# A change to a kernel

A Trainium2 kernel in Tile for eight cores. Each change is traced through the code before it is run; then its result is given, and at the end why.

## The inputs

From the reference program:

~~~python
D_MODEL = 1024
BATCH = 1
SEQ = 256
DEPTH = 2
N_META = 16
Q_BLOCK = 128
N_BRANCH = 4
BRANCH_WIDTH = 512
A_HEADS = 4
A_HEAD_DIM = 64
A_V_DIM = 2 * A_HEAD_DIM
B_HEADS = 4
B_KEY_DIM = 64
B_VAL_DIM = 128
B_GATE_RANK = 16
B_GATE_TAU = 16.0
B_CHUNK = 64
C_HEADS = 4
C_Q_RANK = 256
C_KV_RANK = 128
C_NOPE_DIM = 128
C_ROPE_DIM = 64
C_V_DIM = 128
ROPE_THETA = 10000.0
D_Q_HEADS = 8
D_KV_HEADS = 2
D_HEAD_DIM = 64
WINDOW = 128
N_BUCKETS = 32
MAX_DISTANCE = 128
N_BIAS_COLS = 2 * A_HEADS + D_Q_HEADS
D_FF = 2816
CONV_WIDTH = 3
NORM_EPS = 1e-6
NEG_INF = -1e30
IN_WIDTHS = (
    A_HEADS * 2 * A_HEAD_DIM,
    A_HEADS * 2 * A_HEAD_DIM,
    A_HEADS * A_V_DIM,
    B_HEADS * B_KEY_DIM,
    B_HEADS * B_KEY_DIM,
    B_HEADS * B_VAL_DIM,
    B_HEADS * B_VAL_DIM,
    2 * B_GATE_RANK,
    C_Q_RANK,
    C_KV_RANK,
    C_ROPE_DIM,
    D_Q_HEADS * D_HEAD_DIM,
    D_KV_HEADS * D_HEAD_DIM,
    D_KV_HEADS * D_HEAD_DIM,
    N_BRANCH * D_MODEL,
)
~~~

The reference program's inputs, by name, type and shape, before any split over the cores:

~~~text
x: bfloat16 [1, 256, 1024]
meta_tokens: bfloat16 [16, 1024]
rel_bias_table: bfloat16 [32, 16]
norm_mix_pre: bfloat16 [2, 1024]
norm_mix_post: bfloat16 [2, 1024]
norm_ffn_pre: bfloat16 [2, 1024]
norm_ffn_post: bfloat16 [2, 1024]
w_in: bfloat16 [2, 1024, 8416]
diff_lambda: bfloat16 [2, 4, 64]
diff_subln: bfloat16 [2, 128]
gla_gate_up: bfloat16 [2, 2, 16, 256]
gla_gate_bias: bfloat16 [2, 2, 256]
gla_norm: bfloat16 [2, 128]
mla_q_norm: bfloat16 [2, 256]
mla_w_q_up: bfloat16 [2, 256, 768]
mla_kv_norm: bfloat16 [2, 128]
mla_w_kv_up: bfloat16 [2, 128, 1024]
swa_sinks: bfloat16 [2, 8]
w_branch: bfloat16 [2, 4, 512, 1024]
w_out: bfloat16 [2, 1024, 1024]
ffn_w_up: bfloat16 [2, 1024, 5632]
ffn_conv_w: bfloat16 [2, 3, 5632]
ffn_conv_b: bfloat16 [2, 5632]
ffn_w_down: bfloat16 [2, 2816, 1024]
~~~

## The kernel

This version passes the check below. Parts that the changes do not touch are left out, as marked.

~~~python
import math
from contextlib import nullcontext
import ml_dtypes
import numpy as np
from concourse import mybir
import concourse.bass as bass
A = mybir.ActivationFunctionType
O = mybir.AluOpType
AX = mybir.AxisListType
BF = mybir.dt.bfloat16
F32 = mybir.dt.float32
ALL = [list(range(8))]
T = 272
EPS = 1e-6
NEG = -1e30
CAP = math.exp(44.0)
# ... lines 17 to 19 left out
KCH = [(0, 128), (128, 128), (256, 16)]
# ... lines 21 to 31 left out
    ).astype(np.int32)
    large = np.minimum(large, half - 1)
    return ret + np.where(n < max_exact, n, large)
def _onehots():
    out = np.zeros((33, 544), np.float32)
    for j in range(543):
        rel = j - 271
        out[int(_bucket(np.array(rel))), j] = 1.0
        if abs(rel) > 128:
            out[32, j] = 1.0
    return out
def _rope_table():
    inv = 10000.0 ** (-np.arange(32, dtype=np.float32) / 32)
    ang = np.arange(T, dtype=np.float32)[None, :] * inv[:, None]
    c, s = np.cos(ang), np.sin(ang)
    return np.concatenate([c, c, c, c, -s, s, -s, s], 0).astype(np.float32).reshape(2, 128, T)
def _const_mats():
    ident = np.eye(128, dtype=np.float32)
    anti = ident[::-1]
    sel = np.zeros((128, 4, 34), np.float32)
    sel[0:34, 0] = np.eye(34)
    sel[16:34, 1, 16:34] = np.eye(18)
    sel[0:16, 3, 0:16] = np.eye(16)
    return np.concatenate([ident, anti, sel.reshape(128, 136)], 1).astype(ml_dtypes.bfloat16)
R_NORM = {"norm_mix_pre": 0, "norm_mix_post": 16, "norm_ffn_pre": 32, "norm_ffn_post": 48}
# ... lines 57 to 63 stand in the diff
def kernel(tc, ins, outs):
    nc = tc.nc
    V, S, G, PE = nc.vector, nc.scalar, nc.gpsimd, nc.tensor
    pid = nc.partition_id()
    with (
        tc.sbuf_pool(name="const", bufs=1) as kp,
        tc.sbuf_pool(name="wts", bufs=1) as wp,
        tc.sbuf_pool(name="act", bufs=1) as ap_,
        tc.psum_pool(name="ps", bufs=1) as pp,
    ):
        _Kernel(tc, ins, outs, nc, V, S, G, PE, pid, kp, wp, ap_, pp).run()
class _Kernel:
    def __init__(self, tc, ins, outs, nc, V, S, G, PE, pid, kp, wp, sp, pp):
        self.__dict__.update(locals())
        self.t1 = pid < 4
    def mm(self, shape=(128, T), dt=F32):
        return self.pp.tile(list(shape), dt, name="mm", tag="mm", bufs=4)
    def w2(self):
# ... lines 82 to 92 stand in the diff
            self.tc.add_manual_dep(d.ins, self.gate_inst, SYNC)
        return d
    def table(self, name):
        self.tc.keep_in_program_order(self.S.preload_act_table_set(name))
    def ld(self, out, in_, eng=None, **kw):
        return (eng or self.nc.sync).dma_start(out=out, in_=in_, **kw)
    def warm(self, p, n):
        for _ in range(n):
# ... lines 101 to 109 stand in the diff
        V, G, PE, S = self.V, self.G, self.PE, self.S
        ins, pid = self.ins, self.pid
        act = nc.scalar
        rows = kp.tile([128, 128], BF, name="rows")
        V.memset(rows[:], 0.0)
        mats = kp.tile([128, 392], BF, name="mats")
        self.ld(mats[:], nc.inline_tensor(_const_mats(), name="cmats")[:, :], eng=act)
        chunks = lambda t: t[:, :].rearrange("l (c p) -> (l c) p", p=128)
        self.ld(rows[0:16, :], chunks(ins["norm_mix_pre"]), eng=act)
        self.raw = kp.tile([32, 16], BF, name="tabraw")
        self.ld(self.raw[:], ins["rel_bias_table"][:, :], eng=act)
        self.oh = kp.tile([33, 544], BF, name="oh")
        self.ld(self.oh[:], nc.inline_tensor(_onehots().astype(ml_dtypes.bfloat16), name="onehots")[:, :], eng=act)
        hrow = kp.tile([34, 1024], BF, name="hrow")
        first = pid < 1
        row = nc.s_assert_within(
            (pid + first) * 34 - 16, 18, 222, skip_runtime_bounds_check_because="pid + first lies in 1..7"
        )
        self.ld(hrow[16:34, :], ins["x"][0, bass.ds(pid * 34, 18), :])
        self.ld(hrow[0:16, :], ins["x"][0, bass.ds(row, 16), :])
        mrow = kp.tile([16, 1024], BF, name="mrow")
        self.ld(mrow[:], ins["meta_tokens"][:, :])
        self.ident = mats[:, 0:128]
        self.anti = mats[:, 128:256]
        self.ones = kp.tile([128, T], BF, name="ones")
# ... lines 135 to 137 left out
        pt = self.mm((128, 128), BF)
# ... lines 139 to 141 left out
        ph = self.mm((128, 8, 34))
        sel = mats[:, 256:392]
        for c in range(8):
            PE.matmul(
                ph[:, c, :], lhsT=hrow[:, 128 * c : 128 * c + 128], rhs=sel[0:34, bass.ds(first * 34, 34)],
                start=(c == 0), stop=False,
            )
            PE.matmul(
                ph[:, c, :], lhsT=mrow[:, 128 * c : 128 * c + 128], rhs=sel[0:16, bass.ds(first * 34 + 68, 34)],
# ... lines 151 to 155 left out
        nc, kp, ins, pid = self.nc, self.kp, self.ins, self.pid
# ... lines 157 to 178 left out
    def bias_values(self):
        nc, kp = self.nc, self.kp
        V, G, PE, S = self.V, self.G, self.PE, self.S
        ins, pid = self.ins, self.pid
# ... lines 183 to 192 left out
        for s in range(2):
            p = self.mm((4, 272))
# ... lines 195 to 198 left out
    def bias_tables(self):
        nc, kp = self.nc, self.kp
        V, G, PE, S = self.V, self.G, self.PE, self.S
        ins, pid = self.ins, self.pid
        scr, skall = self.scr, self.skall
        pr = self.mm((128, 10), BF)
        PE.transpose(pr[:], self.rows2[:], self.ident[0:10, 0:10])
        V.tensor_copy(self.vec[:, R_QN : R_QN + 10], pr[:])
        pt = self.mm((128, 2), BF)
# ... lines 208 to 211 left out
        V.tensor_copy(sk[:], skall[:, :, bass.ds(pid * 2, 2)])
        self.sink = kp.tile([128, 2, 5], F32, name="sink")
        V.memset(self.sink[:], 0.0)
        for b in range(2):
            V.tensor_copy(self.sink[:, :, 2 * b : 2 * b + 2], sk[:, :, b : b + 1].broadcast_to([128, 2, 2]))
            V.tensor_copy(self.sink[32 * b : 32 * b + 32, :, 4], sk[32 * b : 32 * b + 32, :, b])
        self.nsink = kp.tile([128, 2, 5], F32, name="nsink")
        V.tensor_scalar(self.nsink[:], self.sink[:], -1.0, None, O.mult)
        self.sel3 = kp.tile([64, 16], BF, name="sel3")
        for b in range(2):
            V.tensor_copy(
                self.sel3[32 * b : 32 * b + 32, :], self.ident[32 * b : 32 * b + 32, 32 * b + 16 : 32 * b + 32]
            )
        self.Bs = bs = kp.tile([128, 2, 3, T], BF, name="bs")
        def toep(out, row, off, dims):
            b = scr[row, off : off + 1]
            self.ld(out, bass.AP(b.tensor, b.offset, dims))
        for st in range(2):
            toep(bs[:, st, 0:2, 16:T], 2 * st + 1, 32, [[1, 128], [128, 2], [1, 256]])
            toep(bs[:, st, 0:2, 0:16], 2 * st, 16, [[1, 128], [128, 2], [1, 16]])
        toep(bs[0:32, :, 2, 16:T], 1, 16, [[1, 32], [1088, 2], [1, 256]])
        toep(bs[0:32, :, 2, 0:16], 0, 0, [[1, 32], [1088, 2], [1, 16]])
    def late_constants(self):
        nc, kp = self.nc, self.kp
        V, G, PE, S = self.V, self.G, self.PE, self.S
# ... lines 237 to 249 stand in the diff
        V.tensor_reduce(ls[:], pr[:], AX.X, O.add)
        S.activation(ls[:], ls[:], A.Exp)
        self.nlam = kp.tile([128, 2], F32, name="nlam")
        V.tensor_tensor(self.nlam[:], ls[:, :, 1], ls[:, :, 0], O.subtract)
        self.gsub = kp.tile([128, 2], F32, name="gsub")
        self.lam5 = kp.tile([128, 2, 5], F32, name="lam5")
        V.memset(self.lam5[:], 1.0)
        for l in range(2):
            li = 0.8 - 0.6 * math.exp(-0.3 * l)
            V.tensor_scalar(self.nlam[:, l : l + 1], self.nlam[:, l : l + 1], -li, None, O.add)
            V.tensor_copy(self.lam5[:, l, 2:4], self.nlam[:, l : l + 1].broadcast_to([128, 2]))
            V.tensor_copy(self.lam5[32:64, l, 4:5], self.nlam[32:64, l : l + 1])
            V.tensor_scalar(self.gsub[:, l : l + 1], self.vec[:, R_SUB + l : R_SUB + l + 1], 1.0 - li, None, O.mult)
    def late_rows(self):
        nc, kp = self.nc, self.kp
        ins, pid = self.ins, self.pid
        rows3 = self.rows3
        for n, r in R_NORM.items():
            if r:
                self.ld_after(rows3[r - 16 : r, :], ins[n][:, :].rearrange("l (c p) -> (l c) p", p=128))
        self.rowsb = rows = kp.tile([8, 2, 352], BF, name="rowsb")
        cw, cb = ins["ffn_conv_w"], ins["ffn_conv_b"]
        o = pid * 352
        self.ld_after(
            rows[0:6], cw[:, :, :].rearrange("l j (g n) -> (l j) g n", g=2)[:, :, bass.ds(o, 352)],
        )
        self.ld_after(rows[6:8], cb[:, :].rearrange("l (g n) -> l g n", g=2)[:, :, bass.ds(o, 352)])
    def conv_constants(self):
        nc, kp = self.nc, self.kp
        V, G, PE, S = self.V, self.G, self.PE, self.S
        ins, pid = self.ins, self.pid
        rows = self.rowsb
        pt = self.mm((128, 64), BF)
        PE.transpose(pt[:], self.rows3[:], self.ident[0:64, 0:64])
        V.tensor_copy(self.vec[:, 16:64], pt[:, 0:48])
        pt = self.mm((128, 8, 8), BF)
        for gv in range(2):
            for i, (f0, n) in enumerate(FCH):
# ... lines 288 to 292 left out
    def weights_attn(self, l):
        wp, ins, pid, ld = self.wp, self.ins, self.pid, self.ld_after
# ... lines 295 to 297 left out
        W = {}
# ... lines 299 to 302 left out
        W["qk0"] = t("w_qk0", 256)
        W["v"] = t("w_v", 192)
        W["lat"] = t("w_lat", 512)
        W["bd"] = t("w_bd", 288)
        a, b, v = W["qk0"], W["bd"], W["v"]
        ld(W["lat"][:, :, 0:448], cols(3104, 448), eng=self.nc.scalar if l == 0 else None)
# ... lines 309 to 311 left out
        self.swap(W["lat"], 384, 448)
        return W
    def swap(self, t, a, b):
        self.G.tensor_copy(t[:, :, b : b + 32], t[:, :, a + 32 : a + 64])
        self.G.tensor_copy(t[:, :, b + 32 : b + 64], t[:, :, a : a + 32])
    def weights_attn2(self, l, W):
        wp, ins, pid, ld = self.wp, self.ins, self.pid, self.ld_after
# ... lines 319 to 321 left out
        b, v = W["bd"], W["v"]
# ... lines 323 to 339 left out
        self.G.memset(W["gu"][:], 0.0)
# ... lines 341 to 343 left out
    def prep_qu(self, W):
        self.swap(W["qu"], 128, 256)
        self.swap(W["qu"], 128, 320)
        self.G.tensor_copy(W["qu"][:, :, 192:256], W["qu"][:, :, 128:192])
    def weights_gate(self, l, W, e):
        if e == 0:
            W["gate"] = self.wp.tile([128, 8, 2, 256], BF, name="w_gate", tag="w_gate")
        self.ld_after(
            W["gate"][:, :, e, :],
# ... lines 353 to 364 left out
                    "n (h p) d -> p (n h) d", p=128
                ),
            )
    def weights_rest(self, l, W):
        wp, ins, pid, ld = self.wp, self.ins, self.pid, self.ld_after
        W["out"] = wp.tile([128, 8, 1024], BF, name="w_out", tag="w_out")
        for i in range(2):
            ld(
                W["out"][:, 4 * i : 4 * i + 4, :],
                ins["w_out"][l, 512 * i : 512 * i + 512, :].rearrange("(c p) n -> p c n", p=128),
            )
    def weights_up(self, l, W, gv):
        if gv == 0:
            W["up"] = self.wp.tile([128, 8, 2, 352], BF, name="w_up", tag="w_up")
        self.ld_after(
            W["up"][:, :, gv, :],
            self.ins["ffn_w_up"][l, :, bass.ds(self.pid * 352 + 2816 * gv, 352)].rearrange("(c p) n -> p c n", p=128),
        )
    def weights_down(self, l, W):
        wp, ins, pid, ld = self.wp, self.ins, self.pid, self.ld_after
        W["dn"] = wp.tile([128, 3, 1024], BF, name="w_dn", tag="w_dn")
        ld(W["dn"][:, 0:2, :], ins["ffn_w_down"][l, bass.ds(pid * 352, 256), :].rearrange("(c p) n -> p c n", p=128))
        ld(W["dn"][0:96, 2, :], ins["ffn_w_down"][l, bass.ds(pid * 352 + 256, 96), :])
    def allgather(self, name, src, f):
        o = self.st(name, [128, 8, f])
# ... lines 390 to 403 stand in the diff
        self.S.activation(r[0:rows], ss, A.Ln, bias=self.eps[0:rows], scale=1.0 / n)
        self.S.activation(r[0:rows], r[0:rows], A.Exp, scale=-0.5)
        return r
    def token_rstd(self, name, src):
        sq = self.st("tok_sq", [128, 8, 34])
        self.S.activation(sq[:], src, A.Square)
        ss = self.mm((128, 34))
        for c in range(8):
            self.PE.matmul(ss[:], lhsT=self.ones[:, 0:128], rhs=sq[:, c, :], start=(c == 0), stop=(c == 7))
        return self.rstd(name, ss[:], 1024, 34)
    def gain(self, name, l):
        r = R_NORM[name] + 8 * l
        return self.vec[:, r : r + 8].unsqueeze(2).broadcast_to([128, 8, 34])
    def prenorm_gather(self, gname, l):
        V = self.V
        hg = self.st("hg", [128, 8, 34], F32)
        V.tensor_tensor(hg[:], self.h[:], self.gain(gname, l), O.mult)
        r = self.token_rstd("rs_pre", self.h[:])
        return self.emit_u(hg, r, True)
    def emit_u(self, hg, r, split):
        V = self.V
        rb = r[:].unsqueeze(1).broadcast_to([128, 8, 34])
        u = self.st("u_own", [128, 2, 8, 34])
        self.u_first = V.tensor_tensor(u[:, 0], hg[:], rb, O.mult).ins
        if split:
            V.tensor_tensor(hg[:], hg[:], rb, O.mult)
            self.u_last = V.tensor_tensor(u[:, 1], hg[:], u[:, 0], O.subtract).ins
            self.u_own = u
        return self.allgather("u_all", u[:, 0].rearrange("p c t -> p (c t)"), T)
# ... lines 433 to 442 left out
    def residual(self, f, scale, gname, l, next_g, next_l, split=False):
        V, S = self.V, self.S
        sq = self.st("tok_sq", [128, 8, 34])
        S.activation(sq[:], f[:], A.Square, scale=scale)
        s3 = self.mm((128, 2, 34))
        if next_g:
            self.sums(s3[:, 1], self.hsq, True, False)
        self.sums(s3[:, 0], sq, next_g is None, True)
        r = self.rstd("rs_post", s3[:, 0], 1024, 34)
        rb = r[:].unsqueeze(1).broadcast_to([128, 8, 34])
        fg = self.st("fg", [128, 8, 34], F32)
        V.scalar_tensor_tensor(fg[:], f[:], scale, self.gain(gname, l), O.mult, O.mult)
        u = None
        if next_g:
            fh = self.st("fh", [128, 8, 34])
            V.tensor_tensor(fh[:], fg[:], self.h[:], O.mult)
            fsq = self.st("fsq", [128, 8, 34])
            S.activation(fsq[:], fg[:], A.Square)
            s4 = self.mm((128, 2, 34))
            self.sums(s4[:, 0], fh, True, False)
            self.sums(s4[:, 1], fsq, False, True)
            hg = self.st("hg", [128, 8, 34], F32)
            V.tensor_tensor(hg[:], fg[:], self.gain(next_g, next_l), O.mult)
            t = self.st("s_next", [128, 34], F32)
            V.tensor_tensor(t[:], r[:], s4[:, 1], O.mult)
            V.scalar_tensor_tensor(t[:], s4[:, 0], 2.0, t[:], O.mult, O.add)
            V.tensor_tensor(t[:], t[:], r[:], O.mult)
            V.tensor_tensor(t[:], t[:], s3[:, 1], O.add)
            r2 = self.rstd("rs_pre", t[:], 1024, 34)
            V.tensor_tensor(hg[:], hg[:], rb, O.mult)
            V.tensor_tensor(hg[:], hg[:], self.hg0[:], O.add)
            u = self.emit_u(hg, r2, split)
        with self.tc.issue_after(self.u_first) if next_g else nullcontext():
# ... lines 476 to 493 stand in the diff
        sq = self.st("lat_sq", [128, 3, 34])
        S.activation(sq[:], lf[:, 0:3, :], A.Square)
        ss = self.mm((128, 2, 34))
# ... lines 497 to 502 stand in the diff
        S.activation(r[:], r[:], A.Exp, scale=-0.5)
        out = self.st("lat_out", [128, 7, 34])
        kt = self.st("lat_kt", [64, 2, 34], F32)
        V.tensor_tensor(kt[:, 0], lf[0:64, 3], self.rope_own[:, 0], O.mult)
        sw = self.st("lat_sw", [64, 34], F32)
        V.tensor_copy(sw[:], lf[64:128, 3])
        V.tensor_tensor(kt[:, 1], sw[:], self.rope_own[:, 1], O.mult)
        V.tensor_tensor(kt[:, 0], kt[:, 0], kt[:, 1], O.add)
        V.tensor_copy(out[0:64, 3], kt[:, 0])
        V.tensor_tensor(out[64:128, 3], kt[:, 0], out[0:64, 3], O.subtract)
        gv = [R_QN + 2 * l, R_QN + 2 * l + 1, R_KVN + l]
        for i in range(3):
            V.scalar_tensor_tensor(
                lf[:, i], lf[:, i], self.vec[:, gv[i] : gv[i] + 1], r[:, i // 2], O.mult, O.mult
            )
        V.tensor_copy(out[:, 0:3], lf[:, 0:3])
        self.lat_last = V.tensor_tensor(out[:, 4:7], lf[:, 0:3], out[:, 0:3], O.subtract).ins
        o = self.allgather("lat_all", out[:].rearrange("p s t -> p (s t)"), 238)
        self.lat = o[:].rearrange("p r (s t) -> p s r t", t=34)
    def scores(self, streams):
        PE = self.PE
        ns = len(streams)
        ws = [self.w2() for _ in streams]
        s3 = self.mm((32 * ns, T))
        dst = lambda si, i: ws[si][:, i, 0:T] if i < 2 else s3[32 * si : 32 * si + 32]
        nt = len(streams[0]["q"])
        for i, (q0, n) in enumerate(QCH):
            for j in range(nt):
                for si, s in enumerate(streams):
                    PE.matmul(
                        dst(si, i), lhsT=s["q"][j][:, q0 : q0 + n], rhs=s["k"][j][:, 0:T],
                        start=(j == 0), stop=(j == nt - 1 and s.get("bias") is None),
                    )
            for si, s in enumerate(streams):
                if s.get("bias") is not None:
                    PE.matmul(
                        dst(si, i), lhsT=self.anti[0:n, 128 - n : 128], rhs=self.Bs[0:n, s["bias"], (1, 0, 2)[i], :],
                        start=False, stop=True,
                    )
        return ws, s3
    def softmax(self, tag, sc, l, scale=1.0, sink=False, mult=None):
        V, S = self.V, self.S
        ws, s3 = sc
# ... lines 546 to 555 left out
        def shift(a, b):
            if scale != 1.0:
                V.tensor_scalar(m[:, a:b], m[:, a:b], scale, None, O.mult)
            if sink:
                V.tensor_tensor(m[:, a:b], m[:, a:b], self.nsink[:, l, a:b], O.min)
        def ends(a, b):
            if sink:
                t = self.st("es" + tag, [128, e + 1], F32)
                V.tensor_tensor(t[:, a:b], m[:, a:b], self.sink[:, l, a:b], O.add)
                S.activation(t[:, a:b], t[:, a:b], A.Exp)
                V.tensor_tensor(z[:, a:b], z[:, a:b], t[:, a:b], O.add)
            V.reciprocal(z[:, a:b], z[:, a:b])
            if mult is not None:
                V.tensor_tensor(z[:, a:b], z[:, a:b], mult[:, a:b], O.mult)
        for si in range(ns):
            V.tensor_reduce(m[:, 2 * si : 2 * si + 2], ws[si][:, :, 0:T], AX.X, O.max, negate=True)
            shift(2 * si, 2 * si + 2)
            for j in (2 * si, 2 * si + 1):
                S.activation(
                    P[:, j, :], ws[si][:, j % 2, 0:T], A.Exp, bias=m[:, j : j + 1], scale=scale, accum_out=z[:, j : j + 1]
# ... lines 576 to 579 left out
        S.activation(
            P[0:nr, e, :], s3[:], A.Exp, bias=m[0:nr, e : e + 1], scale=scale, accum_out=z[0:nr, e : e + 1]
# ... lines 582 to 587 left out
    def transposed(self, tag, sm, group):
        P, dg, dg3 = sm
        e = P.shape[1] - 1
        a, b = 32 * group[0], 32 * group[-1] + 32
        out = []
        for c, (k0, n) in enumerate(KCH):
            pt = self.mm((n, T))
            for i in range(2):
                for si in group:
                    self.PE.matmul(
                        pt[:, 128 * i : 128 * i + 128], lhsT=P[:, 2 * si + i, k0 : k0 + n], rhs=dg[:, 2 * si + i, :],
                        start=(i == 0 and si == group[0]), stop=False,
                    )
            self.PE.matmul(pt[:, 256:T], lhsT=P[a:b, e, k0 : k0 + n], rhs=dg3[a:b, :], start=False, stop=True)
# ... lines 602 to 604 left out
            else:
                self.S.activation(t[:], pt[:], A.Copy)
            out.append(t)
        return out
    def head_norm(self, tag, o, g, width=T):
        sq = self.st("hsq" + tag, [128, T])
        self.S.activation(sq[:], o, A.Square)
        ss = self.mm()
        self.PE.matmul(ss[:], lhsT=self.ones[:, 0:128], rhs=sq[:], start=True, stop=True)
        return self.rstd("hrs" + tag, ss[:], 128, T)
    def arm_ac(self, l, W, uc, q16, kr, o0, gate):
        V, S, PE = self.V, self.S, self.PE
        A_ = self.scores(
            [{"q": [q16[64 * m : 64 * m + 64]], "k": [kr[64 * m : 64 * m + 64]], "bias": m} for m in range(2)]
        )
        lt = self.lat
        ks = [(0, 0), (1, 1), (0, 4), (1, 5)]
        def qup(o):
            return self.group(lambda i: W["qu"][:, ks[i][0], o : o + 128], lambda i: lt[:, ks[i][1]], n=4)
        def pair(name, p, rows=128):
            hi, lo = self.st(name + "h", [128, T]), self.st(name + "l", [rows, T])
            S.activation(hi[:], p, A.Copy)
            V.tensor_tensor(lo[:], p[0:rows], hi[0:rows], O.subtract)
            return hi, lo
        av = []
        for c, (k0, n) in enumerate(KCH):
            p = self.mm((n, 128))
            for d in range(8):
                PE.matmul(p[:], lhsT=uc[:, d, k0 : k0 + n], rhs=W["v"][:, d, 0:128], start=(d == 0), stop=(d == 7))
            t = self.st("av%d" % c, [n, 128])
            S.activation(t[:], p[:], A.Copy)
            av.append(t)
# ... lines 637 to 643 left out
        V.tensor_tensor(qpf[:], qpf[:], qsf[:], O.add)
        kn = self.group(lambda i: W["kvu"][:, 0:128], lambda i: lt[:, 2 + 4 * i], n=2)
# ... lines 646 to 650 left out
        self.G.tensor_copy(klc[:].rearrange("p (r t) -> p r t", t=34), lt[:, 2])
        kpc = self.st("kpc", [128, T])
        self.G.tensor_copy(kpc[:].rearrange("p (r t) -> p r t", t=34), lt[:, 3])
        gate(0)
        C_ = self.scores(
# ... lines 656 to 659 left out
        )
        cv = []
        for c, (k0, n) in enumerate(KCH):
            p = self.mm((n, 128))
            PE.matmul(p[:], lhsT=klc[:, k0 : k0 + n], rhs=W["kvu"][:, 128:256], start=True, stop=True)
            t = self.st("cv%d" % c, [n, 128])
            S.activation(t[:], p[:], A.Copy)
            cv.append(t)
        pt = self.transposed("A", smA, (0, 1))
        o = self.mm()
        for c, (k0, n) in enumerate(KCH):
            PE.matmul(o[:], lhsT=av[c][:], rhs=pt[c][:], start=(c == 0), stop=(c == 2))
        oa = self.st("oA0", [128, T], F32)
        V.tensor_scalar(oa[:], o[:], self.gsub[:, l : l + 1], None, O.mult)
        r = self.head_norm("A", o[:], None)
        V.tensor_tensor(o0[:], oa[:], r[:], O.mult)
        smC = self.softmax("C", C_, l, scale=192.0 ** -0.5)
        gate(1)
        return smC, cv
    def tail_c(self, smC, cv, o1):
        pt = self.transposed("C", smC, (0,))
        o = self.mm()
        for c, (k0, n) in enumerate(KCH):
            self.PE.matmul(o[:], lhsT=cv[c][:], rhs=pt[c][:], start=(c == 0), stop=(c == 2))
        self.V.tensor_copy(o1[:], o[:])
# ... lines 685 to 699 stand in the diff
        gb = self.gb[:, l : l + 1]
        S.activation(ab[:], pre[:], A.Abs, bias=gb)
# ... lines 702 to 708 stand in the diff
            for d in range(8):
                PE.matmul(p[:], lhsT=uc[:, d, k0 : k0 + n], rhs=W["v"][:, d, :], start=(d == 0), stop=(d == 7))
            t = self.st("bv%d" % c, [n, 192])
            S.activation(t[:], p[:], A.Copy)
            bv.append(t)
        smD = self.softmax("D", D_, l, sink=True)
        bqk = self.group(lambda c: bd[:, c, 0:128], us)
        bq = self.st("bqs", [128, T])
        bk = self.st("bks", [128, T])
        for d in range(2):
# ... lines 719 to 728 stand in the diff
            for m in range(2):
                PE.matmul(
# ... lines 731 to 759 stand in the diff
        S.activation(sg[:], sg[:], A.Ln, bias=1.0)
# ... lines 761 to 787 stand in the diff
                self.bias_tables()
        else:
            self.weights_gate(l, W, 0)
        u = u_all[:].rearrange("p r (c t) -> p r c t", c=8)
# ... lines 792 to 808 stand in the diff
        self.weights_gate(l, W, 1)
        self.weights_merge(l, W)
        self.weights_rest(l, W)
        uc = self.st("uc", [128, 8, T])
        for c in range(8):
# ... lines 814 to 853 stand in the diff
        for n in range(4):
            e, half = n // 2, n % 2
            g = (g0, g1)[e][:, bass.ds(own, 4), :]
            y = self.group(
# ... lines 858 to 864 stand in the diff
                V.tensor_tensor(mg[:, :, half, :], three(my[half]), three(m), O.add)
        self.table(LNEXP)
        mr = self.alltoall("mg_rx", mg[:].rearrange("p s e t -> p s (e t)"), 68)
        ms = self.st("ms", [128, 4, 2, 34])
        pair = mr[:].rearrange("p (j b) f -> p j b f", b=2)
        V.tensor_tensor(ms[:].rearrange("p j e t -> p j (e t)"), pair[:, :, 0, :], pair[:, :, 1, :], O.add)
        f = self.mm((128, 8, 34))
        self.warm(f[:].rearrange("p c t -> p (c t)"), 14)
        for c in range(8):
            for k in range(8):
                PE.matmul(
                    f[:, c, :], lhsT=W["out"][:, k, 128 * c : 128 * c + 128], rhs=ms[:, k // 2, k % 2, :],
# ... lines 877 to 883 stand in the diff
            self.prep_qu(self.W1)
        self.table(GELU)
        uf = uf[:].rearrange("p r (c t) -> p r c t", c=8)
        if l == 0:
            self.before_residual("norm_mix_pre", 1)
        fs = []
        for i, (f0, n) in enumerate(FCH):
            cv = []
            for gv in range(2):
                p = self.group(lambda c: W["up"][:, c, gv, f0 : f0 + n], lambda c: uf[:, :, c, :], m=n, warm=24 if i + gv == 0 else 0)
                w = lambda j: self.vecb[0:n, gv * 3 + i, cw_row(l, j) : cw_row(l, j) + 1]
                t = self.st("cv%d%d" % (i, gv), [n, T], F32)
                S.activation(t[:], p[:], A.Identity, scale=w(1), bias=w(3))
                V.scalar_tensor_tensor(t[:, 1:T], p[:, 0 : T - 1], w(0), t[:, 1:T], O.mult, O.add)
                V.scalar_tensor_tensor(t[:, 0 : T - 1], p[:, 1:T], w(2), t[:, 0 : T - 1], O.mult, O.add)
                cv.append(t)
            S.activation(cv[0][:], cv[0][:], A.Gelu_apprx_tanh)
            f = self.st("ff%d" % i, [n, T])
            V.tensor_tensor(f[:], cv[0][:], cv[1][:], O.mult)
            fs.append((f, n))
        part = self.st("part", [128, 8, 8, 34])
        for c in range(8):
            p = self.mm()
            for i, (f, n) in enumerate(fs):
                PE.matmul(
                    p[:], lhsT=W["dn"][0:n, i, 128 * c : 128 * c + 128], rhs=f[:], start=(i == 0), stop=(i == 2)
                )
            src = p[:].rearrange("p (s t) -> p s t", t=34)
            if c % 2:
                S.activation(part[:, :, c, :], src, A.Copy)
            else:
                V.tensor_copy(part[:, :, c, :], src)
        self.table(LNEXP)
        rc = self.alltoall("part_rx", part[:].rearrange("p s c t -> p s (c t)"), T)
        f = self.mm((128, 8, 34))
        ff = f[:].rearrange("p c t -> p (c t)")
        self.warm(ff, 18)
        for r in range(8):
            PE.matmul(ff, lhsT=self.ident, rhs=rc[:, r, :], start=(r == 0), stop=(r == 7))
        if l == 0:
            self.u_next = self.residual(f, 1.0, "norm_ffn_post", l, "norm_mix_pre", 1, split=True)
        else:
            self.residual(f, 1.0, "norm_ffn_post", l, None, None)
    def run(self):
# ... lines 928 to 935 stand in the diff
        self.bias_values()
        self.early_loads()
        self.layer(0, W0)
        self.layer(1, self.W1)
        hb = self.st("hb", [128, 8, 34])
        V.tensor_copy(hb[:], self.h[:])
        pt = self.mm((34, 8, 128), BF)
        for c in range(8):
            PE.transpose(pt[:, c, :], hb[:, c, :], self.ident)
        own = self.st("fin_own", [34, 1024])
        V.tensor_copy(own[:], pt[:].rearrange("p c d -> p (c d)"))
        fin = self.wp.tile([34, 8, 1024], BF, name="fin", tag="w_out")
        with self.tc.collective(replica_groups=ALL, shared_outs=[fin[:]], sems=1) as cc:
            (r,) = cc.sems
            inc = cc.remote_dma_broadcast_einops(fin[:], own[:], remote_sem=r, repeat="R p f -> S p R f")
            cc.wait_inc(r, inc, acquire=[fin[:]])
        out = self.outs[0]
        self.ld(out[0, 18:256, :].rearrange("(r p) d -> p r d", p=34), fin[:, 1:8, :])
        self.ld(out[0, 0:18, :], fin[16:34, 0, :], eng=nc.scalar)
~~~

## The check

Each version is built for the chip and then run in the instruction-level simulator with its race detector on. The run must end, and the outputs must be finite and agree with the reference within bounds. A version can fail by a data race, a semaphore race, a deadlock, NaN or inf, wrong values, a read of memory that it has not written, or a refusal by the build. The simulator fills memory that was never written with NaN and refuses most reads of bytes that still belong to an earlier tile. Tile gives a tile its slot at its first write; tiles of one tag take their slots in the order in which the code first writes them, while other ready work may be reordered; a deadlock over slots is found when the kernel is built.

## Change 1, to the kernel above

~~~diff
--- before.py
+++ after.py
@@ -57,7 +57,7 @@
 R_QN, R_KVN, R_SUB, R_GLA = 64, 68, 70, 72
 SHARE = {
     "part_rx": "oAD", "hrsB": "oA0", "hsqB": "hsqA", "la": "qpf", "absx": "qsf", "dkt": "qnl",
-    "tg0": "ff0", "tg1": "ff1", "tg2": "ff2", "gr0": "cv00", "gr1": "cv01", "ms": "mg",
+    "PD": "PA", "dgD": "dgA", "dhD": "dhA", "ms": "mg",
 }
 def cw_row(l, j):
     return l * 3 + j if j < 3 else 6 + l
@@ -82,11 +82,8 @@
         return self.pp.tile([128, 2, 512], F32, name="w2", tag="w2", bufs=2)
     def st(self, name, shape, dt=BF):
         return self.sp.tile(list(shape), dt, name=name, tag=SHARE.get(name, name))
-    def open_window(self, t):
-        if t is None:
-            self.gate_inst = None
-            return
-        self.gate_inst = self.G.tensor_copy(self.junk[:], t).ins.name
+    def open_window(self):
+        self.gate_inst = self.arrival
     def ld_after(self, out, in_, **kw):
         d = self.ld(out, in_, **kw)
         if self.gate_inst is not None:
@@ -101,9 +98,9 @@
             self.PE.matmul(p, lhsT=self.ones[:, 0:128], rhs=self.ones[:], start=True, stop=True)
     def group(self, lhs, rhs, m=128, n=8, out=None, warm=0):
         p = self.mm((m, T)) if out is None else out
-        self.warm(p[:], warm)
+        self.warm(p if out is not None else p[:], warm)
         for c in range(n):
-            self.PE.matmul(p[:], lhsT=lhs(c), rhs=rhs(c), start=(c == 0), stop=(c == n - 1))
+            self.PE.matmul(p if out is not None else p[:], lhsT=lhs(c), rhs=rhs(c), start=(c == 0), stop=(c == n - 1))
         return p
     def constants(self):
         nc, kp = self.nc, self.kp
@@ -237,13 +234,15 @@
         ins, pid = self.ins, self.pid
         self.rope = kp.tile([128, 2, T], F32, name="rope")
         self.ld_after(self.rope[:], self.rt[:, :, :].rearrange("s p t -> p s t"))
-        self.mf = kp.tile([128, T], BF, name="mf")
-        self.mb = kp.tile([128, 384], BF, name="mb")
-        for t, w, b, cm in ((self.mf, T, 0, -1), (self.mb, 384, 256, 1)):
-            G.memset(t[:], 1.0)
+        self.msk = kp.tile([128, 3, T + 128], BF, name="msk")
+        G.memset(self.msk[:], 1.0)
+        def select(t, w, cm):
             G.affine_select(
-                out=t[:], in_=t[:], pattern=[[-cm, w]], compare_op=O.is_ge, fill=0.0, base=b, channel_multiplier=cm
-            )
+                out=t, in_=t, pattern=[[-cm, w]], compare_op=O.is_ge, fill=0.0, base=0, channel_multiplier=cm
+            )
+        for i, (k0, n) in enumerate(KCH):
+            select(self.msk[0:n, i, k0 : k0 + n], n, 1)
+            select(self.msk[0:n, i, T : T + n], n, -1)
         pr = kp.tile([128, 2, 2, 64], F32, name="lampr")
         V.tensor_tensor(pr[:], self.lamb[:, :, :, 0, :], self.lamb[:, :, :, 1, :], O.mult)
         ls = kp.tile([128, 2, 2], F32, name="lams")
@@ -390,14 +389,14 @@
         with self.tc.collective(replica_groups=ALL, shared_outs=[o[:]], sems=1) as cc:
             (r,) = cc.sems
             inc = cc.remote_dma_broadcast_einops(o[:], src, remote_sem=r, repeat="R p f -> S p R f")
-            cc.wait_inc(r, inc, acquire=[o[:]])
+            self.arrival = cc.wait_inc(r, inc, acquire=[o[:]]).ins.name
         return o
     def alltoall(self, name, src, f):
         o = self.st(name, [128, 8, f])
         with self.tc.collective(replica_groups=ALL, shared_outs=[o[:]], sems=1) as cc:
             (r,) = cc.sems
             inc = cc.remote_dma_broadcast_einops(o[:], src, remote_sem=r, rearrange="R p S f -> S p R f")
-            cc.wait_inc(r, inc, acquire=[o[:]])
+            self.arrival = cc.wait_inc(r, inc, acquire=[o[:]]).ins.name
         return o
     def rstd(self, name, ss, n, width, rows=128):
         r = self.st(name, [128, width], F32)
@@ -476,18 +475,17 @@
             V.tensor_tensor(fg[:], fg[:], rb, O.mult)
             V.tensor_tensor(self.h[:], self.h[:], fg[:], O.add)
         return u
-    def latents(self, l, W, fill):
+    def latents(self, l, W, first, second):
         V, S, PE = self.V, self.S, self.PE
         L = self.mm((128, 4, 2, 34))
-        if l:
-            self.warm(L[:].rearrange("p a b t -> p (a b t)"), 12)
+        self.warm(L[:].rearrange("p a b t -> p (a b t)"), 24 if l else 10)
         for i in range(4):
             for c in range(8):
                 PE.matmul(
                     L[:, i], lhsT=W["lat"][:, c, 128 * i : 128 * i + 128], rhs=self.u_own[:, :, c, :],
                     start=(i == 0 and c == 0), stop=(i == 3 and c == 7),
                 )
-        fill()
+        first()
         lf = self.st("lat_f", [128, 4, 34], F32)
         S.activation(lf[:], L[:, :, 0, :], A.Copy)
         V.tensor_tensor(lf[:], lf[:], L[:, :, 1, :], O.add)
@@ -497,6 +495,7 @@
         for j, i in enumerate((0, 1)):
             PE.matmul(ss[:, 0], lhsT=self.ones[:, 0:128], rhs=sq[:, i], start=(j == 0), stop=False)
         PE.matmul(ss[:, 1], lhsT=self.ones[:, 0:128], rhs=sq[:, 2], start=False, stop=True)
+        second()
         r = self.st("lat_r", [128, 2, 34], F32)
         for i, n in enumerate((256, 128)):
             S.activation(r[:, i], ss[:, i], A.Ln, bias=self.eps[:], scale=1.0 / n)
@@ -685,15 +684,12 @@
     def arm_db(self, l, W, us, uc, q16, kr, o0, gate):
         V, S, G, PE = self.V, self.S, self.G, self.PE
         bd = W["bd"]
+        gl = self.group(lambda c: bd[:, c, 256:288], us, m=32)
+        glt = self.st("glt", [32, T])
+        S.activation(glt[:], gl[:], A.Copy)
         dk = self.group(lambda c: bd[:, c, 128:256], us)
         dkt = self.st("dkt", [128, T])
         V.tensor_copy(dkt[:], dk[:])
-        gl = self.group(lambda c: bd[:, c, 256:288], us, m=32)
-        glt = self.st("glt", [32, T])
-        S.activation(glt[:], gl[:], A.Copy)
-        D_ = self.scores(
-            [{"q": [q16[64 * m : 64 * m + 64]], "k": [dkt[64 * m : 64 * m + 64]], "bias": m} for m in range(2)]
-        )
         la, ab = self.st("la", [128, T], F32), self.st("absx", [128, T], F32)
         pre = self.mm()
         PE.matmul(pre[:], lhsT=W["gu"][:], rhs=glt[:], start=True, stop=True)
@@ -702,7 +698,13 @@
         V.tensor_scalar(la[:], pre[:], gb, 0.0, O.add, O.min)
         S.activation(ab[:], ab[:], A.Exp, scale=-1.0)
         S.activation(ab[:], ab[:], A.Ln, bias=1.0)
-        G.tensor_tensor(la[:], la[:], ab[:], O.subtract)
+        D_ = self.scores(
+            [{"q": [q16[64 * m : 64 * m + 64]], "k": [dkt[64 * m : 64 * m + 64]], "bias": m} for m in range(2)]
+        )
+        V.tensor_tensor(la[:], la[:], ab[:], O.subtract)
+        Bx = self.st("Bx", [128, T], F32)
+        V.tensor_tensor_scan(Bx[:], self.onesf[:], la[:], 0.0, O.mult, O.add)
+        V.tensor_tensor(Bx[64:128], la[64:128], Bx[64:128], O.subtract)
         bv = []
         for c, (k0, n) in enumerate(KCH):
             p = self.mm((n, 192))
@@ -719,10 +721,28 @@
             S.activation(bk[64 * d : 64 * d + 64, :], bqk[64:128, :], A.Copy)
         for d in range(2):
             S.activation(bq[64 * d : 64 * d + 64, :], bqk[0:64, :], A.Copy, scale=0.125)
+        ref = self.st("gref", [128, 3], F32)
+        for d in range(2):
+            p = slice(64 * d, 64 * d + 64)
+            V.tensor_copy(ref[p, 0:2], Bx[p, 63 + d : 192 + d : 128])
+            V.tensor_copy(ref[p, 2:3], Bx[p, 263 + d : 264 + d])
+        pos = self.st("gpos", [128, 2, 3], F32)
+        for i in range(2):
+            V.tensor_scalar(pos[:, i], ref[:], (1.0 / 16, -1.0 / 16)[i], None, O.mult)
+        ke = self.st("ke", [128, T])
+        kx = self.st("kx", [128, T])
+        for i, (k0, n) in enumerate(KCH):
+            S.activation(
+                ke[:, k0 : k0 + n], Bx[:, k0 : k0 + n], A.Exp, bias=pos[:, 0, i : i + 1], scale=-1.0 / 16
+            )
+        V.scalar_tensor_tensor(kx[:], ke[:], CAP, bk[:], O.min, O.mult)
+        qe = self.st("qe", [128, 3, T])
+        qx = self.st("qx", [128, 3, T])
+        for i in range(3):
+            S.activation(qe[:, i, :], Bx[:], A.Exp, bias=pos[:, 1, i : i + 1], scale=1.0 / 16)
+            V.scalar_tensor_tensor(qx[:, i, :], qe[:, i, :], CAP, bq[:], O.min, O.mult)
         gate(0)
-        Bx = self.st("Bx", [128, T], F32)
-        V.tensor_tensor_scan(Bx[:], self.onesf[:], la[:], 0.0, O.mult, O.add)
-        G.tensor_tensor(Bx[64:128], la[64:128], Bx[64:128], O.subtract)
+        gate(1)
         tps = [self.transposed("D%d" % m, smD, (m,)) for m in range(2)]
         od = self.mm()
         for c, (k0, n) in enumerate(KCH):
@@ -731,29 +751,27 @@
                     od[64 * m : 64 * m + 64, :], lhsT=bv[c][:, 128:192], rhs=tps[m][c][:], start=(c == 0), stop=(c == 2)
                 )
         V.tensor_copy(o0[:], od[:])
-        ref = self.st("gref", [128, 3], F32)
-        for d in range(2):
-            p = slice(64 * d, 64 * d + 64)
-            G.tensor_copy(ref[p, 0:2], Bx[p, 63 + d : 192 + d : 128])
-            G.tensor_copy(ref[p, 2:3], Bx[p, 263 + d : 264 + d])
-        pos = self.st("gpos", [128, 2, 3], F32)
-        for i in range(2):
-            G.tensor_scalar(pos[:, i], ref[:], (1.0 / 16, -1.0 / 16)[i], None, O.mult)
-        ke = self.st("ke", [128, T])
-        kx = self.st("kx", [128, T])
+        return bv, kx, qx
+    def tail_b(self, l, W, kr, bv, kx, qx, o1, fill):
+        V, S, PE = self.V, self.S, self.PE
+        xs = []
         for i, (k0, n) in enumerate(KCH):
-            S.activation(
-                ke[:, k0 : k0 + n], Bx[:, k0 : k0 + n], A.Exp, bias=pos[:, 0, i : i + 1], scale=-1.0 / 16
-            )
-        V.scalar_tensor_tensor(kx[:], ke[:], CAP, bk[:], O.min, O.mult)
-        qe = self.st("qe", [128, 3, T])
-        qx = self.st("qx", [128, 3, T])
-        for i in range(3):
-            S.activation(qe[:, i, :], Bx[:], A.Exp, bias=pos[:, 1, i : i + 1], scale=1.0 / 16)
-            V.scalar_tensor_tensor(qx[:, i, :], qe[:, i, :], CAP, bq[:], O.min, O.mult)
-        return bv, kx, qx
-    def tail_b(self, l, W, kr, bv, kx, qx, o1, gate):
-        V, S, PE = self.V, self.S, self.PE
+            e = k0 + n
+            x = self.mm((n, T + n))
+            PE.matmul(x[:, 0:e], lhsT=kx[64:128, k0:e], rhs=qx[64:128, i, 0:e], start=True, stop=True)
+            if e < T:
+                PE.matmul(x[:, e:T], lhsT=kx[0:64, k0:e], rhs=qx[0:64, i, e:T], start=True, stop=True)
+            PE.matmul(x[:, T : T + n], lhsT=kx[0:64, k0:e], rhs=qx[0:64, i, k0:e], start=True, stop=True)
+            att = self.st("att%d" % i, [n, T + n])
+            V.tensor_tensor(att[:], x[:], self.msk[0:n, i, 0 : T + n], O.mult)
+            xs.append(att)
+        fill()
+        ob = self.mm()
+        for i, (k0, n) in enumerate(KCH):
+            PE.matmul(ob[:], lhsT=bv[i][:, 0:128], rhs=xs[i][:, 0:T], start=(i == 0), stop=False)
+            PE.matmul(
+                ob[:, k0 : k0 + n], lhsT=bv[i][:, 0:128], rhs=xs[i][:, T : T + n], start=False, stop=(i == 2)
+            )
         sg = self.st("sg", [128, T], F32)
         V.tensor_scalar(sg[:], kr[:], -1.0, 40.0, O.mult, O.min)
         S.activation(sg[:], sg[:], A.Exp)
@@ -761,27 +779,13 @@
         S.activation(sg[:], sg[:], A.Exp, scale=-1.0)
         rt = self.st("brt", [128, T], F32)
         V.scalar_tensor_tensor(rt[:], kr[:], self.vec[:, R_GLA + l : R_GLA + l + 1], sg[:], O.mult, O.mult)
-        ob = self.mm()
-        gate(1)
-        for i, (k0, n) in enumerate(KCH):
-            e = k0 + n
-            sc = self.mm((n, T))
-            sb = self.mm((n, T))
-            PE.matmul(sc[:, k0:T], lhsT=kx[0:64, k0:e], rhs=qx[0:64, i, k0:T], start=True, stop=True)
-            PE.matmul(sb[:, 0:e], lhsT=kx[64:128, k0:e], rhs=qx[64:128, i, 0:e], start=True, stop=True)
-            att = self.st("att%d" % i, [n, T])
-            atb = self.st("atb%d" % i, [n, T])
-            V.tensor_tensor(att[:, k0:T], sc[:, k0:T], self.mf[0:n, 0 : T - k0], O.mult)
-            V.tensor_tensor(atb[:, 0:e], sb[:, 0:e], self.mb[0:n, 256 - k0 : 256 + n], O.mult)
-            PE.matmul(ob[:, k0:T], lhsT=bv[i][:, 0:128], rhs=att[:, k0:T], start=(i == 0), stop=False)
-            PE.matmul(ob[:, 0:e], lhsT=bv[i][:, 0:128], rhs=atb[:, 0:e], start=False, stop=(i == 2))
         V.tensor_tensor(rt[:], rt[:], ob[:], O.mult)
         r = self.head_norm("B", ob[:], None)
         V.tensor_tensor(o1[:], rt[:], r[:], O.mult)
     def layer(self, l, W):
         V, S, PE, G = self.V, self.S, self.PE, self.G
         u_all = self.prenorm_gather("norm_mix_pre", 0) if l == 0 else self.u_next
-        self.open_window(u_all[0:1, 0, 0:1])
+        self.open_window()
         if l == 0:
             self.weights_attn2(0, W)
             with self.tc.issue_after(self.u_last):
@@ -792,17 +796,18 @@
         us = lambda c: u[:, :, c, :]
         q16 = self.st("q16", [128, T])
         kr = self.st("kr", [128, T])
+        qk = W["qk0"]
         def first():
-            qk = W["qk0"]
             p = self.group(lambda c: qk[:, c, 0:128], us)
             S.activation(q16[:], p[:], A.Copy, scale=0.125)
+        def second():
             p = self.group(lambda c: qk[:, c, 128:256], us)
             S.activation(kr[:], p[:], A.Copy)
-        self.latents(l, W, first)
+        self.latents(l, W, first, second)
         if l == 0:
             with self.tc.issue_after(self.lat_last):
                 self.late_constants()
-        self.open_window(self.lat[0:1, 0, 0, 0:1])
+        self.open_window()
         if l == 0:
             self.prep_qu(W)
             self.weights_gate(l, W, 0)
@@ -814,40 +819,45 @@
             (G if c % 2 else V).tensor_copy(uc[:, c, :].rearrange("p (r t) -> p r t", t=34), u[:, :, c, :])
         o0 = self.st("o0", [128, T])
         o1 = self.st("o1", [128, T])
-        gr = [self.st("gr%d" % n, [128, T], F32) for n in range(2)]
-        logits = lambda n: self.group(lambda c: W["gate"][:, c, n // 2, 128 * (n % 2) : 128 * (n % 2) + 128], us)
+        gr = self.st("gr", [128, 2, T], F32)
+        logits = lambda n, out=None: self.group(
+            lambda c: W["gate"][:, c, n // 2, 128 * (n % 2) : 128 * (n % 2) + 128], us, out=out
+        )
         def gate(n):
             p = logits(n)
-            V.tensor_copy(gr[n][:], p[:])
+            V.tensor_copy(gr[:, n], p[:])
         with self.tc.If(self.t1) as cmp:
             smC, cv = self.arm_ac(l, W, uc, q16, kr, o0, gate)
         with cmp.Else():
             bv, kx, qx = self.arm_db(l, W, us, uc, q16, kr, o0, gate)
-        tg = [self.st("tg%d" % n, [128, T]) for n in range(4)]
+        tg = self.st("tg", [128, 4, T])
+        g0 = self.allgather("oAD", o0[:], T)
+        self.open_window()
+        late = self.w2()
+        def fill():
+            for n in range(2):
+                logits(2 + n, late[:, n, 0:T])
         def tanh():
             self.table(GELU)
-            for n in range(2):
-                self.tc.keep_in_program_order(S.activation(tg[n][:], gr[n][:], A.Tanh, scale=0.5))
-        g0 = self.allgather("oAD", o0[:], T)
-        self.open_window(g0[0:1, 0, 0:1])
+            self.tc.keep_in_program_order(S.activation(tg[:, 0:2], gr[:], A.Tanh, scale=0.5))
         self.weights_up(l, W, 0)
         self.weights_up(l, W, 1)
         if l == 0:
             self.late_rows()
         with self.tc.If(self.t1) as cmp:
+            fill()
             self.tail_c(smC, cv, o1)
             tanh()
         with cmp.Else():
-            self.tail_b(l, W, kr, bv, kx, qx, o1, gate)
+            self.tail_b(l, W, kr, bv, kx, qx, o1, fill)
             tanh()
         g1 = self.allgather("oCB", o1[:], T)
-        self.open_window(g1[0:1, 0, 0:1])
+        self.open_window()
         self.weights_down(l, W)
         if l == 0:
             self.conv_constants()
         self.before_residual("norm_ffn_pre", l)
-        for n in (2, 3):
-            S.activation(tg[n][:], logits(n)[:], A.Tanh, scale=0.5)
+        S.activation(tg[:, 2:4], late[:, :, 0:T], A.Tanh, scale=0.5)
         mg = self.st("mg", [128, 8, 2, 34])
         own = (self.pid % 2) * 4
         my = []
@@ -858,7 +868,7 @@
                 lambda c: W["br"][:, 4 * e + c, 128 * half : 128 * half + 128], lambda c: g[:, c, :], n=4
             )
             m = self.st("my%d" % n, [128, T], F32)
-            V.scalar_tensor_tensor(m[:], tg[n][:], 1.0, y[:], O.add, O.mult)
+            V.scalar_tensor_tensor(m[:], tg[:, n], 1.0, y[:], O.add, O.mult)
             my.append(m)
             if e:
                 three = lambda t: t[:].rearrange("p (s t) -> p s t", t=34)
@@ -877,7 +887,7 @@
                     start=(c == 0 and k == 0), stop=(c == 7 and k == 7),
                 )
         uf = self.residual(f, 0.5, "norm_mix_post", l, "norm_ffn_pre", l)
-        self.open_window(uf[0:1, 0, 0:1])
+        self.open_window()
         if l == 0:
             self.W1 = self.weights_attn(1)
             self.weights_attn2(1, self.W1)
@@ -928,8 +938,7 @@
         nc, V, S, PE = self.nc, self.V, self.S, self.PE
         self.onesf = self.kp.tile([128, T], F32, name="onesf")
         self.G.memset(self.onesf[:], 1.0)
-        self.junk = self.kp.tile([1, 1], BF, name="junk")
-        self.open_window(None)
+        self.gate_inst = None
         self.constants()
         W0 = self.weights_attn(0)
         self.table(LNEXP)
~~~

### Trace

1. Hunks in order.
 - SHARE: the `tg*` and `gr*` aliases go; `PD`, `dgD`, `dhD` take the tags of `PA`, `dgA`, `dhA`.
 - `open_window`: the one-element Pool copy goes; `gate_inst` becomes `self.arrival`, the name of the collective's wait.
 - `group`: `out` may be an access pattern.
 - `late_constants`: `mf`, `mb` become `msk` [128, 3, 400] bf16.
 - `latents`: warm matmuls in both layers; `first` and `second` are split.
 - `arm_db`: `gl` comes first, `D_` later; scan, ref, pos, exps move up and from Pool to Vector; both gates run here.
 - `tail_b`: one `x` tile (n, T+n) per chunk replaces `sc`, `sb`; `att` grows, `atb` goes.
 - `layer`: `gr` and `tg` become single tiles; `late` is a `w2` tile filled in either branch.
 - `run`: `junk` goes.

2. SHARE. Does `PD` in the slot of `PA` lose live bytes? `PA` is last read by `self.transposed("A", smA, (0, 1))` inside `arm_ac`; `PD` is written in `arm_db`, the Else, and read by the `transposed("D%d" % m, ...)` calls there. Both have two streams, so P has five planes in each. Within each layer PA comes before PD in code and neither outlives its branch. Closed.

3. Space. `gr` adds 2176 B, `tg` 2176 B against one unshared 544 B tile, `msk` 2400 B against 544 + 768 = 1312 B. `att` falls from 6 x 544 = 3264 B to 800 + 800 + 576 = 2176 B, and PD saves 5 x 544 = 2720 B besides dgD and dhD. The net is near zero or negative; the full total is not printed.

4. `open_window`. Is each arrival the intended collective? Layer 0: `prenorm_gather` ends in `allgather`. Layer 1: `u_next` comes from `emit_u`, whose last act is the allgather. After `latents` it is `lat_all`; after `o0`, `oAD`; after `o1`, `oCB`; after the residual, `u_all`. Each `open_window()` follows its own gather with no other collective between. Before the first, `gate_inst = None` in `run` precedes `weights_attn(0)`. `ld_after` passes a name, as before. Whether the object returned by `wait_inc` carries `.ins` is not printed; no fault shows.

5. `msk`. For i=1, `select(msk[0:128, 1, 128:256], 128, 1)` keeps p - j >= 0, that is t <= key; the second keeps j >= p in columns 272:400. The old `mb` kept p + 256 - (256 - k0 + t) >= 0, the same rule; the old `mf` agrees with the second. Columns outside hold 1.0, right for all earlier t under the backward product and all later t under the forward one. For i=2 the blocks are 256:272 and 272:288 on 16 partitions. Values match.

6. `latents`. The warm writes all 272 columns of L before the real group. The first real matmul has `start=True` and clears the bank's bits; each later column's first matmul overwrites. The `mm` tiles L, first's p, ss, second's p are at most four. `kr` is now written in `second()`, before either arm. Closed.

7. `arm_db` order. `glt` is written before `pre`; `dkt` before `D_`; `la` before the scan; `Bx` before `ref`, `ref` before `pos`, `bk` and `bq` before `kx`, `qx`. The in-place `V.tensor_tensor(Bx[64:128], la[64:128], Bx[64:128], ...)` has both SBUF inputs at partition 64, one quadrant, so the hang clause of the Trainium skill's VectorE page is not met. The pool is shallow: `s3` of D_ holds one of four `mm` slots while the three `bv` products rotate through the others and are copied out by ScalarE; `softmax` then frees `s3`. `pre` is read by Abs and by `la` before. No cycle.

8. `late`. The scores hold `w2` slots only until softmax. `late` gets its slot at the first write in `fill()`; both branches write `late[:, 0:2, 0:T]` and the later `S.activation(tg[:, 2:4], late[:, :, 0:T], ...)` reads just those columns. Each half is one bank, 1088 B. `W["gate"]` half 1 is loaded before. PSUM: four `mm` banks plus two two-bank `w2` slots is eight. Layer 1's scores take the slot after that activation. `tg` halves are written before `tg[:, n]` is read. Closed.

9. `x` in `tail_b`. Shapes: n=128 gives 400 fp32, 1600 B, one bank; n=16 gives 288. Trips: i=0, e=128: columns 0:128, 128:272, 272:400. i=1, e=256: 0:256, 256:272, 272:400. i=2, e=272: 0:272, the `if` skips, 272:288. Every column is written once. Each matmul has `start=True`; that clears bits, not data, and nothing accumulates, so the values survive.

10. Which PE rows do these use? `lhsT=kx[64:128, k0:e]` sits on row tile 64; the next, `lhsT=kx[0:64, k0:e]`, on row tile 0. Both write all the output partitions of the same `x`, one bank and the same quadrants. The removed code sent these products to `sc = self.mm((n, T))` and `sb = self.mm((n, T))`, two banks. Does anything order the two writes now? The Trainium skill's PSUM page says that different row tiles cannot access one bank at the same time, that software must synchronise them, and that two TensorE writes from different row tiles of one tiling mode into one bank and quadrant raise the collision error. Its TensorE page says that matmuls in distinct row groups start about 4 ns apart, so issue order does not separate them. Tile leaves two TensorE instructions of one bank in queue order only and asks that each row tile have its own PSUM tile.

11. Trip i=0: rows 64-127 stream 128 columns into `x[:, 0:128]`; the next instruction streams 144 from rows 0-63 into `x[:, 128:272]` of that bank. Disjoint columns do not help, as the collision goes by bank and quadrant. Trip i=1 repeats it with 256 and 16 columns. At i=2 the pair is `x[:, 0:272]` then `x[:, 272:288]`.

12. Does untouched code have the same pairing, which would show the check tolerant? In `scores`, the two streams' K=64 products go to separate `ws` tiles, and in `s3` to partitions 0-31 and 32-63, different quadrants. The bias product for `s3[32:64]` has lhsT from partition 0 after a row-64 product there. The third chunk's height is not printed; the 32-row slice of `s3` implies 32, a tiling other than the 64-row one, with another matmul between. That weakens the certainty but is not the adjacent same-mode pair of `x`.

13. Rest of `tail_b`: `ob[:]` starts at i=0 over all 272 columns; the diagonal adds to `ob[:, k0:k0+n]` with K=n, rows from 0, so those accumulate in order. `fill()` uses other banks. `rt` and `sg` are written before use.

14. Weighing: values, masks, slots and windows close. The one open fault is the unordered pair of row tiles in the bank of `x`, met first at i=0 of layer 0 on the cores in the Else branch. The forecast is a PSUM bank conflict; the remaining doubt is whether the detector models row tiles.

Verdict before the run: it fails with a data race (chance of passing: 33 in 100).

### Result

The version failed with a data race.

~~~text
concourse.bass_interp.WorkerRaceCondition: Worker process crashed during simulation: 5 (exit code 1), 6 (exit code 1), 7 (exit code 1), 8 (exit code 1)
Worker 5 raised bass_rust.PsumBankConflict: PSUM bank conflict (core 4): PE WRITE(mm_903) and the earlier PE WRITE(mm_903) both use PSUM bank 0, partitions 0-31, and nothing orders them: the earlier instruction is PE instruction #384 and engine PE is only synchronized with PE instructions through #370. PSUM collision: two Tensor Engine matmuls from different row tiles (stationary operands at SBUF partitions 64 and 0, tiling mode 64x128) write the same PSUM bank quadrant (partitions 0-127 and 0-127) without ordering. The PE array runs different row tiles of one tiling mode concurrently; on trn2 [cut]
Prior Instruction I-904 :  PE Matmult wait:S[DVE_88]>=94 out=[dt.float32@mm_903_set:[[400, 128], [1, 128]]] in=[dt.bfloat16@qx_774_set+52224:[[816, 64], [1, 128]], dt.bfloat16@kx_768_set+17408:[[272, 64], [1, 128]]] start_tensor_calc=True stop_tensor_calc=True tile_size=(64, 128) tile_position=(64, 0) ldweights=False  layer=timed_kernel
Current Instruction I-905 :  PE Matmult out=[dt.float32@mm_903_set+128:[[400, 128], [1, 144]]] in=[dt.bfloat16@qx_774_set+128:[[816, 64], [1, 144]], dt.bfloat16@kx_768_set:[[272, 64], [1, 128]]] start_tensor_calc=True stop_tensor_calc=True tile_size=(64, 128) tile_position=(0, 0) ldweights=False  layer=timed_kernel
Prior Instruction Traceback:
File "kernel.py", line 74, in kernel
_Kernel(tc, ins, outs, nc, V, S, G, PE, pid, kp, wp, ap_, pp).run()
File "kernel.py", line 947, in run
self.layer(0, W0)
File "kernel.py", line 852, in layer
self.tail_b(l, W, kr, bv, kx, qx, o1, fill)
File "kernel.py", line 761, in tail_b
PE.matmul
~~~

## Trying a fix

Steps 10 and 11 found this: I-904 from partition 64 into columns 0:128 and I-905 from partition 0 into 128:272 of mm_903 are trip i=0. The cut message names bank 0, both 64x128 mode. Here each row tile gets its own `mm` tile.

~~~diff
--- before.py
+++ after.py
@@ -758,11 +758,13 @@
         for i, (k0, n) in enumerate(KCH):
             e = k0 + n
+            xb = self.mm((n, T))
             x = self.mm((n, T + n))
-            PE.matmul(x[:, 0:e], lhsT=kx[64:128, k0:e], rhs=qx[64:128, i, 0:e], start=True, stop=True)
+            PE.matmul(xb[:, 0:e], lhsT=kx[64:128, k0:e], rhs=qx[64:128, i, 0:e], start=True, stop=True)
             if e < T:
                 PE.matmul(x[:, e:T], lhsT=kx[0:64, k0:e], rhs=qx[0:64, i, e:T], start=True, stop=True)
             PE.matmul(x[:, T : T + n], lhsT=kx[0:64, k0:e], rhs=qx[0:64, i, k0:e], start=True, stop=True)
             att = self.st("att%d" % i, [n, T + n])
-            V.tensor_tensor(att[:], x[:], self.msk[0:n, i, 0 : T + n], O.mult)
+            V.tensor_tensor(att[:, 0:e], xb[:, 0:e], self.msk[0:n, i, 0:e], O.mult)
+            V.tensor_tensor(att[:, e : T + n], x[:, e : T + n], self.msk[0:n, i, e : T + n], O.mult)
             xs.append(att)
         fill()
~~~

`xb` takes only row tile 64 and `x` only row tile 0, so two live tiles keep the products in separate banks. Reads match the written columns, and both together fill `att`. Each trip takes two of four `mm` slots and Vector frees them before `ob` is needed; SBUF is unchanged. The remaining risk is a later fault, in `late`, the shared `PD` or the new windows, which this stop could have hidden. Chance of passing: 82 in 100.

The patched version passed the check.

The pass confirms that `xb` and `x`, one per row tile, cure the reported fault with no wait added, and that `late`, the shared `PD` and the windows hold in the check; the patched version was not run on a chip. `msk`, the wide `att` and the single `ob` stay. Given up are the one shared PSUM tile and the one masking product per chunk. The printed code shows no second place to mend.

## Why change 1 failed

The deciding rule is the Trainium skill's PSUM page: row tiles of one tiling mode may run at once, so software must keep their writes to one bank and quadrant apart. The removed `sc` and `sb` did that, as two live tiles in separate banks. The fault is real on a chip as well: that page measured error 1004 for such pairs at 4 or more fp32 columns.

The trace in hindsight. The forecast was right, and for the real cause: steps 10 and 11 decided it. One clause of step 1 is wrong: the exps stay on ScalarE and the scan was already on Vector, so only the two subtractions, `ref` and `pos` move from Pool to Vector; the fault does not depend on it. The doubt of step 14, whether the detector models row tiles, is settled by the message. Step 12 leaned on the unprinted third chunk of `QCH`; the reported pair does not depend on it, and the patched version passes with `scores` untouched. Step 3's "near zero or negative" rested on the unprinted sizes of `dgD` and `dhD`: the terms it lists come to +1088 B before those two are taken off, and the build found room. Step 4's doubt about `.ins` is settled too, since the version was built and run.

To carry over. When matmuls that contract over different partition ranges (here 64-127 and 0-63) are merged into one PSUM tile, check that they do not write the same bank and quadrant as different row tiles of one tiling mode; disjoint columns and issue order do not protect them, while a separate PSUM tile for each row tile does.
